# A change to a kernel

A Trainium2 kernel in Tile for eight cores. Each change is traced through the code before it is run; then its result is given, and at the end why.

## The reference

~~~python
import math
import jax, jax.numpy as jnp
from jax import lax
import numpy as np
D_MODEL = 1024
BATCH = 1
SEQ = 512
DEPTH = 1
HEAD_DIM = 64
N_HEADS_A = 8
N_HEADS_B = 8
WIDTH_A = N_HEADS_A * HEAD_DIM
WIDTH_B = N_HEADS_B * HEAD_DIM
ROPE_DIM = HEAD_DIM // 4
ROPE_THETA = 500000.0
IDX_HEADS = 8
IDX_DIM = 64
TOPK_MAX = 256
BLOCK_Q = 128
D_FF = 4 * D_MODEL
EPS = 1e-6
IN_SPLITS = (WIDTH_A, WIDTH_A, WIDTH_A,
             WIDTH_B, WIDTH_B, WIDTH_B,
             IDX_HEADS * IDX_DIM, IDX_DIM,
             IDX_HEADS,
             D_MODEL, D_MODEL)
IN_COLS = sum(IN_SPLITS)
kernel_name = "hybrid_dsa_stickbreaking_sqrelu_block"
def rmsnorm(x, g):
    x32 = x.astype(jnp.float32)
    y = x32 * lax.rsqrt(jnp.mean(x32 * x32, axis=-1, keepdims=True) + EPS)
    return (y * g.astype(jnp.float32)).astype(x.dtype)
def rope_tables(seq_len):
    pos = jnp.arange(seq_len, dtype=jnp.float32)
    inv_freq = ROPE_THETA ** (-jnp.arange(0, ROPE_DIM, 2, dtype=jnp.float32) / ROPE_DIM)
    ang = pos[:, None] * inv_freq[None, :]
    return jnp.cos(ang), jnp.sin(ang)
def partial_rope(x, cos, sin):
    half = ROPE_DIM // 2
    x1 = x[..., :half]
    x2 = x[..., half:ROPE_DIM]
    cos = cos.astype(x.dtype)
    sin = sin.astype(x.dtype)
    return jnp.concatenate([x1 * cos - x2 * sin, x2 * cos + x1 * sin, x[..., ROPE_DIM:]], axis=-1)
def to_blocks(a, nblk):
    return a.reshape((a.shape[0], nblk, BLOCK_Q) + a.shape[2:]).swapaxes(0, 1)
def from_blocks(a):
    a = a.swapaxes(0, 1)
    return a.reshape((a.shape[0], a.shape[1] * a.shape[2]) + a.shape[3:])
def token_mixers(q_a, k_a, v_a, q_b, k_b, v_b, q_i, k_i, w_i):
    L = q_a.shape[1]
    nblk = L // BLOCK_Q
    topk = min(TOPK_MAX, L // 4)
    f32 = jnp.float32
    key_pos = jnp.arange(L, dtype=jnp.int32)
    scale = HEAD_DIM ** -0.5
    idx_scale = (IDX_DIM ** -0.5) * (IDX_HEADS ** -0.5)
    def block_fn(args):
        qa, qi, wi, qb, t0 = args
        t = t0 + jnp.arange(BLOCK_Q, dtype=jnp.int32)
        rel = jax.nn.relu(jnp.einsum('bqhd,bsd->bqhs', qi, k_i).astype(f32))
        isc = jnp.einsum('bqhs,bqh->bqs', rel, wi.astype(f32)) * idx_scale
        causal = key_pos[None, :] <= t[:, None]
        isc = jnp.where(causal[None], isc, -jnp.inf)
        _, sel = lax.top_k(isc, topk)
        valid = sel <= t[None, :, None]
        kg = jax.vmap(lambda kb, ib: kb[ib])(k_a, sel)
        vg = jax.vmap(lambda vb, ib: vb[ib])(v_a, sel)
        logit = jnp.einsum('bqhd,bqkhd->bqhk', qa, kg).astype(f32) * scale
        logit = jnp.where(valid[:, :, None, :], logit, -jnp.inf)
        p = jax.nn.softmax(logit, axis=-1).astype(vg.dtype)
        oa = jnp.einsum('bqhk,bqkhd->bqhd', p, vg)
        z = jnp.einsum('bqhd,bshd->bhqs', qb, k_b).astype(f32) * scale
        strict = (key_pos[None, :] < t[:, None])[None, None]
        log_1mb = jnp.where(strict, jax.nn.log_sigmoid(-z), 0.0)
        after = lax.cumsum(log_1mb, axis=3, reverse=True) - log_1mb
        att = jnp.where(strict, jnp.exp(jax.nn.log_sigmoid(z) + after), 0.0)
        ob = jnp.einsum('bhqs,bshd->bqhd', att.astype(v_b.dtype), v_b)
        return oa, ob
    starts = jnp.arange(nblk, dtype=jnp.int32) * BLOCK_Q
    oa, ob = lax.map(block_fn, (to_blocks(q_a, nblk), to_blocks(q_i, nblk),
                                to_blocks(w_i, nblk), to_blocks(q_b, nblk), starts))
    return from_blocks(oa), from_blocks(ob)
def setup_float32(seed: int = 0) -> dict:
    key = jax.random.key(0)
    ks = jax.random.split(key, 16)
    f32 = jnp.float32
    nrm = lambda k, shape, fan_in: jax.random.normal(k, shape, f32) * (fan_in ** -0.5)
    gain = lambda k: 1.0 + 0.05 * jax.random.normal(k, (DEPTH, D_MODEL), f32)
    return {
        "x": jax.random.normal(ks[0], (BATCH, SEQ, D_MODEL), f32),
        "c": jax.random.normal(ks[1], (BATCH, D_MODEL), f32),
        "w_ada": nrm(ks[2], (DEPTH, D_MODEL, 6 * D_MODEL), D_MODEL),
        "b_ada": 0.01 * jax.random.normal(ks[3], (DEPTH, 6 * D_MODEL), f32),
        "g_pre_mix": gain(ks[4]),
        "w_in": nrm(ks[5], (DEPTH, D_MODEL, IN_COLS), D_MODEL),
        "w_up_a": nrm(ks[6], (DEPTH, WIDTH_A, D_MODEL), WIDTH_A),
        "w_up_b": nrm(ks[7], (DEPTH, WIDTH_B, D_MODEL), WIDTH_B),
        "w_out": nrm(ks[8], (DEPTH, D_MODEL, D_MODEL), D_MODEL),
        "g_post_mix": gain(ks[9]),
        "g_pre_ffn": gain(ks[10]),
        "w_ff1": nrm(ks[11], (DEPTH, D_MODEL, D_FF), D_MODEL),
        "w_ff2": nrm(ks[12], (DEPTH, D_FF, D_MODEL), D_FF),
        "g_post_ffn": gain(ks[13]),
    }
def reference_float32(x, c, w_ada, b_ada, g_pre_mix, w_in, w_up_a, w_up_b, w_out, g_post_mix,
              g_pre_ffn, w_ff1, w_ff2, g_post_ffn):
    B, L, D = x.shape
    cos, sin = rope_tables(L)
    cos_h, sin_h = cos[:, None, :], sin[:, None, :]
    split_at = list(np.cumsum(IN_SPLITS)[:-1])
    for l in range(DEPTH):
        mod = jax.nn.silu(c) @ w_ada[l] + b_ada[l]
        sh1, sc1, ga1, sh2, sc2, ga2 = [m[:, None, :] for m in jnp.split(mod, 6, axis=-1)]
        h = rmsnorm(x, g_pre_mix[l]) * (1.0 + sc1) + sh1
        proj = h @ w_in[l]
        qa, ka, va, qb, kb, vb, qi, ki, wi, gate_a, gate_b = jnp.split(proj, split_at, axis=-1)
        heads = lambda t, n: t.reshape(B, L, n, HEAD_DIM)
        qa = partial_rope(heads(qa, N_HEADS_A), cos_h, sin_h)
        ka = partial_rope(heads(ka, N_HEADS_A), cos_h, sin_h)
        va = heads(va, N_HEADS_A)
        qb, kb, vb = heads(qb, N_HEADS_B), heads(kb, N_HEADS_B), heads(vb, N_HEADS_B)
        qi = partial_rope(qi.reshape(B, L, IDX_HEADS, IDX_DIM), cos_h, sin_h)
        ki = partial_rope(ki, cos, sin)
        oa, ob = token_mixers(qa, ka, va, qb, kb, vb, qi, ki, wi)
        ya = oa.reshape(B, L, WIDTH_A) @ w_up_a[l]
        yb = ob.reshape(B, L, WIDTH_B) @ w_up_b[l]
        merged = jax.nn.sigmoid(gate_a) * ya + jax.nn.sigmoid(gate_b) * yb
        y = merged @ w_out[l]
        x = x + ga1 * rmsnorm(y, g_post_mix[l])
        h = rmsnorm(x, g_pre_ffn[l]) * (1.0 + sc2) + sh2
        u = jax.nn.relu(h @ w_ff1[l])
        y = (u * u) @ w_ff2[l]
        x = x + ga2 * rmsnorm(y, g_post_ffn[l])
    return x
_drawn_inputs = setup_float32
def setup_float32(seed=0):
    import zlib
    import numpy as np
    out = dict(_drawn_inputs(seed))
    spreads = {}
    factors = {'b_ada': 2.92}
    for name, (base, spread) in spreads.items():
        noise = np.random.default_rng([zlib.crc32(name.encode()), seed]).standard_normal(out[name].shape)
        drawn = base * np.exp(spread * noise) if base else spread * noise
        out[name] = __import__('jax').numpy.asarray(drawn.astype(out[name].dtype))
    for name, factor in factors.items():
        out[name] = (out[name] * factor).astype(out[name].dtype)
    return out
def setup_inputs():
    return {k: jnp.asarray(v).astype(jnp.bfloat16) for k, v in setup_float32(0).items()}
def reference(**inputs):
    out = reference_float32(**{k: v.astype(jnp.float32) for k, v in inputs.items()})
    return jax.tree.map(lambda v: v.astype(jnp.bfloat16), out)
~~~

## The kernel

This version passes the check below. Parts that the changes do not touch are left out, as marked.

~~~python
import numpy as np
import ml_dtypes
import concourse.bass as bass
import concourse.tile as tile
from concourse import mybir
AF = mybir.ActivationFunctionType
OP = mybir.AluOpType
AX = mybir.AxisListType
BF = mybir.dt.bfloat16
F32 = mybir.dt.float32
RG = [list(range(8))]
EPS = 1e-6
NEG = -1e30
bf16 = ml_dtypes.bfloat16
def input_shard_spec():
    R = ("core_a", "core_b", "hbm")
    return {
        "c": (None, R),
        "w_ada": (None, R, None),
        "w_ff1": (None, None, R),
        "w_ff2": (None, R, None),
    }
def _tables():
# ... lines 24 to 27 left out
    cs = np.zeros((128, 512))
    cs[0:64] = 1.0
    cs[0:8] = cos.T
    cs[8:16] = cos.T
    cs[64:72] = -sin.T
    cs[72:80] = sin.T
    rows = np.concatenate([cos, cos, -sin, sin], axis=1).astype(np.float32)
    k = np.arange(512)
    cm = np.where(k[None, :] <= k[:, None], 0.0, NEG)
# ... lines 37 to 41 left out
    strict = np.where(p[None, :] > p[:, None], 0.0, NEG)
    pack = np.concatenate([np.eye(128), d0, d1, ntri, nones, strict], axis=1)
    return cs.astype(bf16), rows, cm.astype(bf16), pack.astype(bf16), (d0 + d1).astype(np.float32)
def kernel(tc, ins, outs):
# ... lines 46 to 51 left out
    pack_d = nc.inline_tensor(pack_np, name="tbl_pack")
    dsum_d = nc.inline_tensor(dsum_np, name="tbl_dsum")
    x_d = ins["x"][0]
    win_d = ins["w_in"][0]
    ET = mybir.EngineType
    chain = []
    def dep(a, b, why):
        tc.add_manual_dep(
            a.ins, b.ins.name,
# ... lines 61 to 63 left out
    def load(dst, src, after=None):
        i = nc.sync.dma_start(out=dst, in_=src)
        if after is not None:
            dep(i, after, "pace")
        if len(chain) >= 2:
            dep(i, chain[-2], "pace")
        chain.append(i)
        return i
    def coll(o, i, kind, pat, stream):
        with tc.collective(replica_groups=RG, shared_outs=[o], sems=1, stream=stream) as cc:
            (r,) = cc.sems
            n = cc.remote_dma_broadcast_einops(o, i, remote_sem=r, **{kind: pat})
            cc.wait_inc(r, n, acquire=[o])
    def kslices(src):
        return src.rearrange("(k p) c -> p k c", p=128)
    with tc.sbuf_pool(name="sb", bufs=1) as sb:
        cur_pool = [sb]
        def T(shape, dt, name, **kw):
            return cur_pool[0].tile(shape, dt, name=name, **kw)
        def M(shape, dt, name, **kw):
            return sb.tile(shape, dt, name=name, **kw)
        sb1_cm = tc.sbuf_pool(name="sb1", bufs=1)
        sb1 = sb1_cm.__enter__()
        nc.scalar.preload_act_table_set("natural_log_exp_and_others")
        pid = nc.sync.partition_id()
        r64 = pid * 64
        pidv = nc.vector.partition_id()
        craw = M([128, 1], BF, "craw")
        nc.scalar.dma_start(out=craw[:], in_=ins["c"][0].rearrange("(p o) -> p o", o=1))
# ... lines 93 to 109 stand in the diff
        load_wq(0)
        cs = M([128, 512], BF, "cs")
        rows = M([64, 32], F32, "rows")
        cm = M([128, 256], BF, "cm")
# ... lines 114 to 126 stand in the diff
        with tc.psum_pool(name="p1", bufs=1) as p1, tc.manual_schedule(engines={ET.PE, ET.Activation, ET.DVE}):
            pwarm = p1.tile([128, 512], F32, name="pwarm")
            def dummy(n):
                for _ in range(n):
                    nc.tensor.matmul(pwarm[:], warm[:, 0:128], warm[:], start=True, stop=True)
            cden = M([128, 1], F32, "cden")
            nc.scalar.activation(cden[:], craw[:], AF.Exp, scale=-1.0)
            nc.vector.tensor_scalar(cden[:], cden[:], 1.0, None, op0=OP.add)
            nc.vector.reciprocal(cden[:], cden[:])
            nc.vector.tensor_tensor(silu[:], craw[:], cden[:], op=OP.mult)
            ss = M([128, 4], F32, "ss")
            nc.vector.memset(ss[:], 1.0)
            rstd = M([128, 4], F32, "rstd")
            junk = sb1.tile([128, 1024], BF, name="junk")
            junk2 = sb1.tile([128, 1024], BF, name="junk2")
            xn = [sb1.tile([128, 1024], BF, name=f"xn{i}") for i in range(4)]
            tpb = [p1.tile([128, 2, 512], BF, name=f"tpb{i}") for i in range(4)]
            pmod = p1.tile([128, 16], F32, name="pmod")
            pvec = p1.tile([128, 128], BF, name="pvec")
            pm = M([128, 16], F32, "pm")
            pmg = M([128, 8, 16], F32, "pmg")
            def sumsq(i):
                if i % 2 == 0:
                    nc.scalar.activation(junk[:], xt[i][:], AF.Square, accum_out=ss[:, i:i + 1])
                else:
                    nc.vector.scalar_tensor_tensor(junk2[:], xt[i][:], 1.0, xt[i][:], op0=OP.mult, op1=OP.mult, accum_out=ss[:, i:i + 1])
            def norm(i):
                nc.scalar.activation(rstd[:, i:i + 1], ss[:, i:i + 1], AF.Ln, scale=1.0 / 1024, bias=eps[:])
                nc.scalar.activation(rstd[:, i:i + 1], rstd[:, i:i + 1], AF.Exp, scale=-0.5)
                nc.vector.tensor_scalar(xn[i][:], xt[i][:], rstd[:, i:i + 1], None, op0=OP.mult)
            def xpose(i):
                for d in range(8):
                    nc.tensor.transpose(tpb[d // 2][:, d % 2, 128 * i:128 * i + 128], xn[i][:, 128 * d:128 * d + 128], ident)
            dummy(10)
            sumsq(0)
# ... lines 162 to 202 stand in the diff
        load(wvv[:, :, 0:64], kslices(win_d[:, bass.ds(r64 + 1024, 64)]))
        load(wvv[:, :, 64:128], kslices(win_d[:, bass.ds(r64 + 2560, 64)]))
# ... lines 205 to 223 stand in the diff
            load(wupa[:, 2 * i:2 * i + 2, :], kslices(ins["w_up_a"][0][256 * i:256 * i + 256, :]))
        wout = M([128, 8, 1024], BF, "wout")
        for i in range(4):
            load(wout[:, 2 * i:2 * i + 2, :], kslices(ins["w_out"][0][256 * i:256 * i + 256, :]))
        xr = M([128, 512], BF, "xr")
        for h in range(2):
            load(xr[64 * h:64 * h + 64, :], x_d[bass.ds(r64, 64), 512 * h:512 * h + 512])
        wf1 = M([128, 8, 512], BF, "wf1")
        for i in range(2):
            load(wf1[:, 4 * i:4 * i + 4, :], kslices(ins["w_ff1"][0][512 * i:512 * i + 512, :]))
        wf2 = M([128, 4, 1024], BF, "wf2")
        for i in range(2):
            load(wf2[:, 2 * i:2 * i + 2, :], kslices(ins["w_ff2"][0][256 * i:256 * i + 256, :]))
        sb2_cm = tc.sbuf_pool(name="sb2", bufs=1, reuse_waits="tile")
        cur_pool[0] = sb2_cm.__enter__()
        p2_cm = tc.psum_pool(name="p2", bufs=1, reuse_waits="tile")
        p2 = p2_cm.__enter__()
        def bank(tag, bufs, dt=F32):
            return p2.tile([128, 512 if dt == F32 else 1024], dt, name="bank" + tag + ("b" if dt == BF else ""), tag=tag, bufs=bufs)
        W_ = lambda dt=F32: bank("w", 3, dt)
        Z_ = lambda: bank("z", 4)
        A_ = lambda: bank("a", 1)
        ms = tc.manual_schedule(engines={ET.PE, ET.Activation, ET.DVE, ET.Pool})
        ms.__enter__()
# ... lines 248 to 256 stand in the diff
            nc.gpsimd.tensor_copy(wki[:, a:b, 72:80], wq[:, a:b, 512:520])
        nc.gpsimd.tensor_copy(wka[:, :, 64:72], wka[:, :, 8:16])
        nc.gpsimd.tensor_copy(wka[:, :, 72:80], wka[:, :, 0:8])
        def q_matmul(w):
            pq = W_()
            for k in range(8):
                nc.tensor.matmul(pq[0:64, :], hTo[:, k, :], w[:, k, 0:512], start=(k == 0), stop=(k == 7))
            return pq
        def rope(q, src, eng, name):
            cosb = rows[:, 0:16].unsqueeze(1).to_broadcast([64, 8, 16])
            t1 = T([64, 8, 16], F32, name + "_t1")
            t2 = T([64, 8, 16], F32, name + "_t2")
            eng.tensor_tensor(t1[:], src[:, :, 0:16], cosb, op=OP.mult)
            eng.tensor_tensor(t2[:, :, 0:8], src[:, :, 8:16], rows[:, 16:24].unsqueeze(1).to_broadcast([64, 8, 8]), op=OP.mult)
            eng.tensor_tensor(t2[:, :, 8:16], src[:, :, 0:8], rows[:, 24:32].unsqueeze(1).to_broadcast([64, 8, 8]), op=OP.mult)
            for e in range(2):
                eng.tensor_tensor(q[:, :, e, 0:16], t1[:], t2[:], op=OP.add)
        def q_transpose(q):
            pt = W_(BF)
            for h in range(8):
                nc.tensor.transpose(pt[:, 64 * h:64 * h + 64], q[:, h, :, :].rearrange("p e d -> p (e d)"), ident[0:64, 0:64])
            return pt
        pk = W_()
        proj(pk[:], wki)
        kki = T([128, 512], BF, "kki")
        nc.vector.tensor_tensor(kki[:], pk[:], cs[:], op=OP.mult)
        pw = W_()
        for k in range(8):
            for e in range(2):
                nc.tensor.matmul(pw[64 * e:64 * e + 64, 0:8], hTo[:, k, :], wq[:, k, 576:584], start=(k == 0), stop=(k == 7), skip_group_check=True)
        wsc = T([128, 8], F32, "wsc")
        nc.scalar.copy(wsc[:], pw[:, 0:8])
        pq = q_matmul(wq)
        dgw = T([128, 4, 128], BF, "dgw")
        for h in range(4):
            nc.vector.tensor_scalar(dgw[:, h, :], ident, wsc[:, 4 + h:5 + h], None, op0=OP.mult)
        qi = T([64, 8, 2, 64], BF, "qi")
        pv = pq[0:64, :].rearrange("p (h d) -> p h d", h=8)
        rope(qi, pv, nc.vector, "qi")
        nc.scalar.activation(qi[:, :, :, 16:64], pv[:, :, 16:64].unsqueeze(2).to_broadcast([64, 8, 2, 48]), AF.Copy)
        pka = W_()
        proj(pka[:], wka)
        pt = q_transpose(qi)
        qdi = T([128, 8, 64], BF, "qdi")
# ... lines 301 to 306 stand in the diff
            for hh in range(2):
                h = 2 * g + hh
                nc.tensor.matmul(ps[0:64, 256 * hh:256 * hh + 256], qdi[:, h, :], kki[:, 0:256], start=True, stop=True, skip_group_check=True)
                nc.tensor.matmul(ps[64:128, 256 * hh:256 * hh + 256], qdi[:, h, :], kki[:, 256:512], start=True, stop=True, skip_group_check=True)
            pss.append((g, ps))
        for g, ps in pss:
            if g >= 2:
                nc.scalar.activation(rel[:, 2 * g:2 * g + 2, :].rearrange("p a b -> p (a b)"), ps[:], AF.Relu)
            else:
                for hh in range(2):
                    h = 2 * g + hh
                    nc.vector.tensor_scalar(rel[:, h, :], ps[:, 256 * hh:256 * hh + 256], 0.0, wsc[:, h:h + 1], op0=OP.max, op1=OP.mult)
        pacc = A_()
        nc.tensor.matmul(pacc[:, 0:256], ident, cm[:], start=True, stop=False)
        order = (4, 5, 0, 1, 6, 7, 2, 3)
        for h in order:
# ... lines 323 to 338 stand in the diff
        vb = T([128, 4, 64], BF, "vb")
        pvv = W_()
        for t in range(4):
            for k in range(8):
                nc.tensor.matmul(pvv[:, 128 * t:128 * t + 128], hT[:, k, 128 * t:128 * t + 128], wvv[:, k, :], start=(k == 0), stop=(k == 7))
        pvw = pvv[:].rearrange("p (t c) -> p t c", t=4)
        nc.scalar.copy(va[:], pvw[:, :, 0:64])
        nc.scalar.copy(vb[:], pvw[:, :, 64:128])
        vag = T([128, 8, 4, 64], BF, "vag")
        coll(vag[:], va[:], "repeat", "R p t c -> S p R t c", "va")
        pqk = W_()
        proj(pqk[:], wqkb)
        qb = T([64, 512], BF, "qb")
# ... lines 352 to 357 stand in the diff
        for j in range(3, -1, -1):
            W = 512 - 128 * j
            pz[j] = Z_()
            nc.tensor.matmul(pz[j][:, 0:W], kb[:, 128 * j:128 * j + 128], qb[:, 128 * j:512], start=True, stop=False, skip_group_check=True)
            nc.tensor.matmul(pz[j][:, 0:128], ident, strict, start=False, stop=True, skip_group_check=True)
        pg = []
        eg = T([128, 2, 512], F32, "eg")
        sg = T([128, 2, 512], BF, "sg")
        for w in (wga, wgb):
            t = W_()
            proj(t[:], w)
            pg.append(t)
        zs = {}
        zc = {}
        for j in range(3, -1, -1):
            W = 512 - 128 * j
            zs[j] = T([128, W], F32, f"zs{j}")
            zc[j] = T([128, W], F32, f"zc{j}")
            sp[j] = T([128, W], BF, f"sp{j}")
            nc.scalar.activation(zc[j][:], pz[j][:, 0:W], AF.Abs)
            nc.scalar.activation(zs[j][:], pz[j][:, 0:W], AF.Relu)
            nc.scalar.activation(zc[j][:], zc[j][:], AF.Exp, scale=-1.0)
            nc.scalar.activation(zc[j][:], zc[j][:], AF.Ln, bias=1.0)
# ... lines 381 to 393 stand in the diff
            for jj in range(j + 1, 4):
                o_ = 128 * (jj - j)
# ... lines 396 to 404 stand in the diff
        ob = T([64, 512], BF, "ob")
# ... lines 406 to 415 stand in the diff
        pmb = T([128, 32], F32, "pmb")
        nc.scalar.copy(pmb[:], pmB[:, 0:32])
        pmbg = T([128, 8, 32], F32, "pmbg")
        coll(pmbg[:], pmb[:], "repeat", "R p f -> S p R f", "mod")
        modB = M([128, 32], F32, "modB")
        r4 = T([128, 4, 32], F32, "r4")
        nc.gpsimd.tensor_tensor(r4[:], pmbg[:, 0:4, :], pmbg[:, 4:8, :], op=OP.add)
        nc.gpsimd.tensor_tensor(r4[:, 0:2, :], r4[:, 0:2, :], r4[:, 2:4, :], op=OP.add)
        nc.gpsimd.tensor_tensor(modB[:], r4[:, 0, :], r4[:, 1, :], op=OP.add)
# ... lines 425 to 465 stand in the diff
        nmx, p, sm, dg, pT = ([None] * 4 for _ in range(5))
        def soft(t):
            nmx[t] = T([128, 1], F32, f"nmx{t}")
            nc.vector.tensor_reduce(nmx[t][:], pl[t][:], axis=AX.X, op=OP.max, negate=True)
            p[t] = T([128, 512], BF, f"p{t}")
            sm[t] = T([128, 1], F32, f"sm{t}")
            nc.scalar.activation(p[t][:], pl[t][:], AF.Exp, bias=nmx[t][:], accum_out=sm[t][:])
        def back(t):
            nc.vector.reciprocal(sm[t][:], sm[t][:])
            dg[t] = T([128, 128], BF, f"dg{t}")
            nc.vector.tensor_scalar(dg[t][:], ident, sm[t][:], None, op0=OP.mult)
            ptp = W_()
            for kt in range(4):
                nc.tensor.matmul(ptp[:, 128 * kt:128 * kt + 128], p[t][:, 128 * kt:128 * kt + 128], dg[t][:], start=True, stop=True)
            return ptp
        def pv_evac(t, ptp):
            pT[t] = T([128, 4, 128], BF, f"pT{t}")
            if t in (0, 1):
                nc.scalar.copy(pT[t][:].rearrange("p a b -> p (a b)"), ptp[:])
            else:
                nc.vector.tensor_copy(pT[t][:].rearrange("p a b -> p (a b)"), ptp[:])
        def pv_mm(t, po):
            for e in range(2):
                for kt in range(4):
                    nc.tensor.matmul(po[64 * e:64 * e + 64, 64 * t:64 * t + 64], vag[:, 2 * t + e, kt, :], pT[t][:, kt, 64 * e:64 * e + 64], start=(kt == 0), stop=(kt == 3), skip_group_check=True)
        soft(0)
# ... lines 492 to 518 stand in the diff
        sb3_cm = tc.sbuf_pool(name="sb3", bufs=1, reuse_waits="tile")
        cur_pool[0] = sb3_cm.__enter__()
        p3_cm = tc.psum_pool(name="p3", bufs=1, reuse_waits="tile")
        p2 = p3_cm.__enter__()
        ms = tc.manual_schedule(engines={ET.PE, ET.Activation, ET.DVE, ET.Pool})
        ms.__enter__()
        py = bank("y", 1)
        for k in range(8):
            for h in range(2):
                nc.tensor.matmul(py[64 * h:64 * h + 64, :], mT[:, k, :], wout[:, k, 512 * h:512 * h + 512], start=(k == 0), stop=(k == 7), skip_group_check=True)
        sq = T([128, 512], BF, "sq")
        def row_rstd(src, name):
            a = T([128, 1], F32, name + "_ss")
            nc.scalar.activation(sq[:], src, AF.Square, accum_out=a[:])
            pb = bank("s", 1)
            nc.tensor.matmul(pb[:, 0:1], dsum[:], a[:], start=True, stop=True)
            r = T([128, 1], F32, name + "_r")
            nc.scalar.activation(r[:], pb[:, 0:1], AF.Ln, scale=1.0 / 1024, bias=eps[:])
            nc.scalar.activation(r[:], r[:], AF.Exp, scale=-0.5)
# ... lines 538 to 540 left out
        nc.vector.scalar_tensor_tensor(x1[:], py[:], r1[:], G[0][:], op0=OP.mult, op1=OP.mult)
        nc.vector.tensor_tensor(x1[:], x1[:], xr[:], op=OP.add)
        r2 = row_rstd(x1[:], "n2")
        hn = T([128, 512], BF, "hn")
        nc.vector.tensor_scalar(hn[:], x1[:], r2[:], None, op0=OP.mult)
        h2 = T([128, 8, 64], BF, "h2")
        pth = [bank("t", 2, BF) for _ in range(2)]
        for j in range(4):
            nc.tensor.transpose(pth[j % 2][:, 128 * (j // 2):128 * (j // 2) + 128], hn[:, 128 * j:128 * j + 128], ident)
        for j in range(4):
            for h in range(2):
                dt = 4 * h + j
                src = pth[j % 2][:, 128 * (j // 2) + 64 * h:128 * (j // 2) + 64 * h + 64]
                if j % 2 == 0:
                    nc.vector.tensor_scalar(h2[:, dt, :], src, s2[:, dt:dt + 1], modB[:, 8 + dt:9 + dt], op0=OP.mult, op1=OP.add)
                else:
                    nc.scalar.activation(h2[:, dt, :], src, AF.Identity, scale=s2[:, dt:dt + 1], bias=modB[:, 8 + dt:9 + dt])
        hg = T([128, 8, 8, 64], BF, "hg")
        coll(hg[:], h2[:], "repeat", "R p t f -> S p R t f", "h2")
        u2 = T([128, 4, 512], BF, "u2")
        ur = T([128, 4, 512], BF, "ur")
        for c in range(4):
# ... lines 563 to 566 left out
            nc.vector.tensor_tensor(u2[:, c, :], ur[:, c, :], ur[:, c, :], op=OP.mult)
        zr = []
        for j in range(4):
            zsend = T([128, 2, 512], BF, f"zsend{j}")
            for h in range(2):
# ... lines 572 to 575 left out
                if h == 0:
                    nc.scalar.copy(zsend[:, h, :], pzz[:])
# ... lines 578 to 580 left out
            coll(z[:], zsend[:], "rearrange", "R p t (S f) -> S p R t f", f"z{j}")
            zr.append(z)
        pf = bank("y", 1)
        for j in range(4):
            for r in range(8):
                nc.tensor.matmul(pf[:, 128 * j:128 * j + 128], zr[j][:, r, :, :], ident, start=(r == 0), stop=(r == 7))
        r3 = row_rstd(pf[:], "n3")
        yf = T([128, 512], F32, "yf")
        nc.vector.scalar_tensor_tensor(yf[:], pf[:], r3[:], G[1][:], op0=OP.mult, op1=OP.mult)
        ob16 = T([128, 512], BF, "ob16")
        nc.vector.tensor_tensor(ob16[:], yf[:], x1[:], op=OP.add)
        og = T([128, 8, 512], BF, "og")
        coll(og[:], ob16[:], "repeat", "R p f -> S p R f", "og")
# ... lines 594 to 599 left out
~~~

## The check

Each version is built for the chip and then run in the instruction-level simulator with its race detector on. The run must end, and the outputs must be finite and agree with the reference within bounds. A version can fail by a data race, a semaphore race, a deadlock, NaN or inf, wrong values, a read of memory that it has not written, or a refusal by the build. The simulator fills memory that was never written with NaN and refuses most reads of bytes that still belong to an earlier tile. Tile gives a tile its slot at its first write; tiles of one tag take their slots in the order in which the code first writes them, while other ready work may be reordered; a deadlock over slots is found when the kernel is built.

## Change 1, to the kernel above

~~~diff
--- before.py
+++ after.py
@@ -93,17 +93,19 @@
         xt = [sb1.tile([128, 1024], BF, name=f"xt{i}") for i in range(4)]
         wadaA = sb1.tile([128, 2048], BF, name="wadaA")
         pack = M([128, 6, 128], BF, "pack")
-        for i in range(3):
+        nc.sync.dma_start(out=xt[0][:], in_=x_d[0:128, :])
+        nc.scalar.dma_start(out=pack[:, 0, :], in_=pack_d[:, 0:128])
+        for i in range(1, 4):
             nc.sync.dma_start(out=xt[i][:], in_=x_d[128 * i:128 * i + 128, :])
-        nc.scalar.dma_start(out=pack[:], in_=pack_d[:, :].rearrange("p (a c) -> p a c", a=6))
         nc.sync.dma_start(out=wadaA[:], in_=ins["w_ada"][0][:, 0:2048])
-        nc.sync.dma_start(out=xt[3][:], in_=x_d[384:512, :])
         ident, d0, d1, ntri, nones, strict = (pack[:, i, :] for i in range(6))
-        vecr = M([128, 128], BF, "vecr")
-        nc.vector.memset(vecr[:], 0.0)
-        nc.gpsimd.dma_start(out=vecr[0:48, :], in_=ins["b_ada"][0].rearrange("(a c) -> a c", c=128))
-        for i, nm in enumerate(("g_pre_mix", "g_post_mix", "g_pre_ffn", "g_post_ffn")):
-            nc.gpsimd.dma_start(out=vecr[48 + 8 * i:56 + 8 * i, :], in_=ins[nm][0].rearrange("(a c) -> a c", c=128))
+        vecr = [M([64, 128], BF, f"vecr{i}") for i in range(2)]
+        for v in vecr:
+            nc.vector.memset(v[:], 0.0)
+        b_ada = ins["b_ada"][0].rearrange("(a c) -> a c", c=128)
+        nc.gpsimd.dma_start(out=vecr[0][0:48, :], in_=b_ada)
+        for t, o_, nm in ((0, 48, "g_pre_mix"), (1, 0, "g_post_mix"), (1, 8, "g_pre_ffn"), (1, 16, "g_post_ffn")):
+            nc.gpsimd.dma_start(out=vecr[t][o_:o_ + 8, :], in_=ins[nm][0].rearrange("(a c) -> a c", c=128))
         wq = M([128, 8, 584], BF, "wq")
         def load_wq(i, after=None):
             return load(wq[:, 2 * i:2 * i + 2, :], kslices(win_d[256 * i:256 * i + 256, 3072:3656]), after)
@@ -114,13 +116,15 @@
         dsum = M([128, 128], F32, "dsum")
         eps = M([128, 1], F32, "eps")
         warm = M([128, 512], BF, "warm")
-        neg1 = M([128, 1], F32, "neg1")
         nc.gpsimd.memset(warm[:], 0.0)
         nc.vector.memset(eps[:], EPS)
-        nc.gpsimd.memset(neg1[:], -1.0)
+        wki = M([128, 8, 128], BF, "wki")
+        wka = M([128, 8, 128], BF, "wka")
+        nc.gpsimd.memset(wki[:, :, 80:128], 0.0)
+        nc.gpsimd.memset(wka[:, :, 80:128], 0.0)
         hT = M([128, 8, 512], BF, "hT")
         hTo = M([128, 8, 64], BF, "hTo")
-        vecs = M([128, 80], F32, "vecs")
+        vecs = M([128, 88], F32, "vecs")
         modA = M([128, 16], F32, "modA")
         s1 = M([128, 8], F32, "s1")
         silu = M([128, 1], BF, "silu")
@@ -162,41 +166,39 @@
             sumsq(1)
             norm(0)
             sumsq(2)
+            sumsq(3)
             norm(1)
             xpose(0)
-            nc.tensor.transpose(pvec[:], vecr[:], ident)
+            norm(2)
+            xpose(1)
             for m in range(16):
                 nc.tensor.matmul(pmod[:, m:m + 1], wadaA[:, 128 * m:128 * m + 128], silu[:], start=True, stop=True)
             nc.scalar.copy(pm[:], pmod[:])
             coll(pmg[:], pm[:], "repeat", "R p f -> S p R f", "mod")
-            xpose(1)
-            sumsq(3)
-            norm(2)
+            norm(3)
             xpose(2)
-            norm(3)
+            for t in range(2):
+                nc.tensor.transpose(pvec[:, 64 * t:64 * t + 64], vecr[t][:], ident[0:64, 0:64])
             xpose(3)
             dummy(3)
-            nc.vector.tensor_copy(vecs[:], pvec[:, 0:80])
+            nc.vector.tensor_copy(vecs[:], pvec[:, 0:88])
             red = nc.vector.tensor_reduce(modA[:], pmg[:].rearrange("p r f -> p f r"), axis=AX.X, op=OP.add)
             nc.vector.tensor_tensor(modA[:], modA[:], vecs[:, 0:16], op=OP.add)
             nc.vector.scalar_tensor_tensor(s1[:], modA[:, 8:16], 1.0, vecs[:, 48:56], op0=OP.add, op1=OP.mult)
-            for b in range(4):
-                for dd in range(2):
-                    d = 2 * b + dd
-                    if b % 2 == 0:
-                        nc.scalar.activation(hT[:, d, :], tpb[b][:, dd, :], AF.Identity, scale=s1[:, d:d + 1], bias=modA[:, d:d + 1])
-                    else:
-                        nc.vector.tensor_scalar(hT[:, d, :], tpb[b][:, dd, :], s1[:, d:d + 1], modA[:, d:d + 1], op0=OP.mult, op1=OP.add)
+            for d in (0, 4, 1):
+                nc.scalar.activation(hT[:, d, :], tpb[d // 2][:, d % 2, :], AF.Identity, scale=s1[:, d:d + 1], bias=modA[:, d:d + 1])
+            for d in (2, 3, 6, 7, 5):
+                nc.vector.tensor_scalar(hT[:, d, :], tpb[d // 2][:, d % 2, :], s1[:, d:d + 1], modA[:, d:d + 1], op0=OP.mult, op1=OP.add)
             nc.vector.tensor_copy(hTo[:, 0:4, :], hT[:, 0:4, bass.ds(pidv * 64, 64)])
             nc.vector.tensor_copy(hTo[:, 4:8, :], hT[:, 4:8, bass.ds(pidv * 64, 64)])
         sb1_cm.__exit__(None, None, None)
         load_wq(1)
-        load_wq(2, red)
+        load_wq(2)
         load_wq(3)
         nc.sync.dma_start(out=cs[:], in_=cs_d[:, :])
         nc.sync.dma_start(out=rows[:], in_=rows_d[bass.ds(r64, 64), :])
-        wka = M([128, 8, 128], BF, "wka")
         load(wka[:, :, 0:64], kslices(win_d[:, bass.ds(r64 + 512, 64)]))
+        nc.sync.dma_start(out=pack[:, 1:6, :], in_=pack_d[:, 128:768].rearrange("p (a c) -> p a c", a=5))
         for h in range(2):
             nc.sync.dma_start(out=cm[64 * h:64 * h + 64, :], in_=cm_d[bass.ds(r64, 64), 256 * h:256 * h + 256])
         wvv = M([128, 8, 128], BF, "wvv")
@@ -205,19 +207,19 @@
         wqkb = M([128, 8, 128], BF, "wqkb")
         load(wqkb[:, :, 0:64], kslices(win_d[:, bass.ds(r64 + 1536, 64)]))
         load(wqkb[:, :, 64:128], kslices(win_d[:, bass.ds(r64 + 2048, 64)]))
+        wqa = M([128, 8, 512], BF, "wqa")
+        for i in range(2):
+            load(wqa[:, 4 * i:4 * i + 4, :], kslices(win_d[512 * i:512 * i + 512, 0:512]))
         wga = M([128, 8, 128], BF, "wga")
         load(wga[:], kslices(win_d[:, bass.ds(pid * 128 + 3656, 128)]))
         wgb = M([128, 8, 128], BF, "wgb")
         load(wgb[:], kslices(win_d[:, bass.ds(pid * 128 + 4680, 128)]))
-        wqa = M([128, 8, 512], BF, "wqa")
+        wadaB = M([128, 4096], BF, "wadaB")
         for i in range(2):
-            load(wqa[:, 4 * i:4 * i + 4, :], kslices(win_d[512 * i:512 * i + 512, 0:512]))
+            load(wadaB[:, 2048 * i:2048 * i + 2048], ins["w_ada"][0][:, 2048 + 2048 * i:4096 + 2048 * i])
         wupb = M([64, 8, 1024], BF, "wupb")
         for i in range(2):
             load(wupb[:, 4 * i:4 * i + 4, :], ins["w_up_b"][0][256 * i:256 * i + 256, :].rearrange("(k p) c -> p k c", p=64))
-        wadaB = M([128, 4096], BF, "wadaB")
-        for i in range(2):
-            load(wadaB[:, 2048 * i:2048 * i + 2048], ins["w_ada"][0][:, 2048 + 2048 * i:4096 + 2048 * i])
         nc.sync.dma_start(out=dsum[:], in_=dsum_d[:, :])
         wupa = M([128, 4, 1024], BF, "wupa")
         for i in range(2):
@@ -248,9 +250,6 @@
         def proj(dst, w, n=8):
             for k in range(8):
                 nc.tensor.matmul(dst, w[:, k, :], hT[:, k, :], start=(k == 0), stop=(k == 7))
-        wki = T([128, 8, 128], BF, "wki")
-        nc.gpsimd.memset(wki[:, :, 80:128], 0.0)
-        nc.gpsimd.memset(wka[:, :, 80:128], 0.0)
         for a, b in ((0, 4), (4, 8)):
             nc.gpsimd.tensor_copy(wki[:, a:b, 0:64], wq[:, a:b, 512:576])
             nc.gpsimd.tensor_copy(wki[:, a:b, 64:72], wq[:, a:b, 520:528])
@@ -301,6 +300,7 @@
         nc.vector.tensor_copy(qdi[:].rearrange("p h r -> p (h r)"), pt[:, 0:512])
         rel = T([128, 8, 256], BF, "rel")
         kka = T([128, 512], BF, "kka")
+        nc.vector.tensor_tensor(kka[:], pka[:], cs[:], op=OP.mult)
         pss = []
         for g in (2, 0, 3, 1):
             ps = Z_()
@@ -323,16 +323,29 @@
             nc.tensor.matmul(pacc[:, 0:256], dgw[:, h - 4, :] if h >= 4 else ident, rel[:, h, :], start=False, stop=(h == order[-1]))
         S0 = T([128, 256], F32, "S0")
         nc.vector.tensor_copy(S0[:], pacc[:, 0:256])
-        nc.vector.tensor_tensor(kka[:], pka[:], cs[:], op=OP.mult)
         SA = T([128, 256], F32, "SA")
         SB = T([128, 256], F32, "SB")
         L = T([128, 128], F32, "L")
         cur, nxt = S0, SA
+        Lsw = T([128, 128], F32, "Lsw")
+        def swap(i, h):
+            if i >= 0:
+                nc.vector.tensor_copy(Lsw[64 * h:64 * h + 64, 8 * i:8 * i + 8], L[64 - 64 * h:128 - 64 * h, 8 * i:8 * i + 8])
         for i in range(16):
             nc.vector.max(out=L[:, 8 * i:8 * i + 8], in_=cur[:])
+            swap(i - 1, 0)
             if i < 15:
                 nc.vector.match_replace(out=nxt[:], in_to_replace=L[:, 8 * i:8 * i + 8], in_values=cur[:], imm_value=-3e38)
                 cur, nxt = nxt, (SB if nxt is SA else SA)
+            swap(i - 1, 1)
+        swap(15, 0)
+        swap(15, 1)
+        Lm = T([128, 128], F32, "Lm")
+        nc.vector.scalar_tensor_tensor(Lm[:], L[:], -9e29, Lsw[:, ::-1], op0=OP.max, op1=OP.max)
+        thr = T([128, 1], F32, "thr")
+        nc.vector.tensor_reduce(thr[:], Lm[:], axis=AX.X, op=OP.min)
+        mb = T([128, 256], BF, "mb")
+        nc.vector.tensor_scalar(mb[:], S0[:], thr[:], NEG, op0=OP.is_lt, op1=OP.mult)
         kkg = T([128, 8, 512], BF, "kkg")
         coll(kkg[:], kka[:], "repeat", "R p f -> S p R f", "ka")
         va = T([128, 4, 64], BF, "va")
@@ -352,6 +365,13 @@
         kb = T([64, 512], BF, "kb")
         nc.scalar.activation(qb[:], pqk[0:64, :], AF.Copy, scale=0.125)
         nc.scalar.copy(kb[:], pqk[64:128, :])
+        pqa = q_matmul(wqa)
+        qa = T([64, 8, 2, 64], BF, "qa")
+        qaf = T([64, 8, 64], F32, "qaf")
+        nc.scalar.activation(qaf[:].rearrange("p h d -> p (h d)"), pqa[0:64, :], AF.Copy, scale=0.125)
+        rope(qa, qaf, nc.gpsimd, "qa")
+        for e in range(2):
+            nc.gpsimd.tensor_copy(qa[:, :, e, 16:64], qaf[:, :, 16:64])
         pz = [None] * 4
         sp = [None] * 4
         att = [None] * 4
@@ -381,13 +401,9 @@
             nc.gpsimd.tensor_tensor(sp[j][:], zc[j][:], zs[j][:], op=OP.add)
         for g in range(2):
             nc.scalar.activation(eg[:, g, :], pg[g][:], AF.Exp, scale=-1.0)
-        pqa = q_matmul(wqa)
-        qa = T([64, 8, 2, 64], BF, "qa")
-        qaf = T([64, 8, 64], F32, "qaf")
-        nc.scalar.activation(qaf[:].rearrange("p h d -> p (h d)"), pqa[0:64, :], AF.Copy, scale=0.125)
-        rope(qa, qaf, nc.gpsimd, "qa")
-        for e in range(2):
-            nc.gpsimd.tensor_copy(qa[:, :, e, 16:64], qaf[:, :, 16:64])
+        pta = q_transpose(qa)
+        qda = T([128, 8, 64], BF, "qda")
+        nc.scalar.activation(eg[:], eg[:], AF.Ln, bias=1.0)
         for j in range(3, -1, -1):
             W = 512 - 128 * j
             nc.tensor.matmul(pz[j][:, 0:W], ntri, sp[j][:], start=False, stop=(j == 3), skip_group_check=True)
@@ -396,9 +412,10 @@
                 nc.tensor.matmul(pz[j][:, o_:W], nones, sp[jj][:], start=False, stop=(jj == 3), skip_group_check=True)
             att[j] = T([128, W], BF, f"att{j}")
             nc.scalar.activation(att[j][:], pz[j][:, 0:W], AF.Exp)
-        pta = q_transpose(qa)
-        qda = T([128, 8, 64], BF, "qda")
         nc.scalar.copy(qda[:].rearrange("p h r -> p (h r)"), pta[:, 0:512])
+        nc.scalar.activation(sg[:], eg[:], AF.Exp, scale=-1.0)
+        gg = M([128, 8, 2, 64], BF, "gg")
+        coll(gg[:], sg[:], "rearrange", "R p g (S f) -> S p R g f", "gg")
         pob = A_()
         for j in range(4):
             nc.tensor.matmul(pob[0:64, 128 * j:512], vb[:, j, :], att[j][:], start=(j == 0), stop=(j == 3), skip_group_check=True)
@@ -406,10 +423,6 @@
         nc.scalar.copy(ob[:], pob[0:64, :])
         obg = T([64, 8, 64], BF, "obg")
         coll(obg[:], ob[:].rearrange("p (s f) -> p s f", s=8), "rearrange", "R p S f -> S p R f", "ob")
-        nc.gpsimd.tensor_scalar(eg[:], eg[:], 1.0, None, op0=OP.add)
-        nc.gpsimd.tensor_tensor(sg[:], eg[:], neg1[:].unsqueeze(1).to_broadcast([128, 2, 512]), op=OP.pow)
-        gg = M([128, 8, 2, 64], BF, "gg")
-        coll(gg[:], sg[:], "rearrange", "R p g (S f) -> S p R g f", "gg")
         pmB = W_()
         for m in range(32):
             nc.tensor.matmul(pmB[:, m:m + 1], wadaB[:, 128 * m:128 * m + 128], silu[:], start=True, stop=True)
@@ -425,41 +438,23 @@
         nc.gpsimd.tensor_tensor(modB[:], modB[:], vecs[:, 16:48], op=OP.add)
         s2 = M([128, 8], F32, "s2")
         nc.gpsimd.tensor_scalar(s2[:], modB[:, 16:24], 1.0, None, op0=OP.add)
-        nc.gpsimd.tensor_tensor(s2[:], s2[:], vecs[:, 64:72], op=OP.mult)
+        nc.gpsimd.tensor_tensor(s2[:], s2[:], vecs[:, 72:80], op=OP.mult)
         gcol = M([128, 16], BF, "gcol")
-        nc.gpsimd.tensor_tensor(gcol[:, 0:8], modB[:, 0:8], vecs[:, 56:64], op=OP.mult)
-        nc.gpsimd.tensor_tensor(gcol[:, 8:16], modB[:, 24:32], vecs[:, 72:80], op=OP.mult)
-        pyb = A_()
-        for ct in range(8):
-            for h in range(8):
-                nc.tensor.matmul(pyb[:, 64 * ct:64 * ct + 64], wupb[:, h, 128 * ct:128 * ct + 128], obg[:, h, :], start=(h == 0), stop=(h == 7))
-        G = []
-        for q in range(2):
-            pgm = W_()
-            for h in range(2):
-                for j in range(4):
-                    cc = 8 * q + 4 * h + j
-                    nc.tensor.matmul(pgm[64 * h:64 * h + 64, 128 * j:128 * j + 128], gcol[:, cc:cc + 1].to_broadcast([128, 64]), ident, start=True, stop=True)
-            Gt = M([128, 512], F32, f"G{q}")
-            nc.scalar.copy(Gt[:], pgm[:])
-            G.append(Gt)
+        nc.gpsimd.tensor_tensor(gcol[:, 0:8], modB[:, 0:8], vecs[:, 64:72], op=OP.mult)
+        nc.gpsimd.tensor_tensor(gcol[:, 8:16], modB[:, 24:32], vecs[:, 80:88], op=OP.mult)
+        def dummy2(n):
+            t = W_()
+            for _ in range(n):
+                nc.tensor.matmul(t[:], warm[:, 0:128], warm[:], start=True, stop=True)
         pl = []
         for t in range(4):
             p_ = Z_()
             for e in range(2):
                 nc.tensor.matmul(p_[64 * e:64 * e + 64, :], qda[:, 2 * t + e, :], kkg[:, 2 * t + e, :], start=True, stop=False, skip_group_check=True)
             pl.append(p_)
-        Lsw = T([128, 128], F32, "Lsw")
-        nc.scalar.copy(Lsw[0:64, :], L[64:128, :])
-        nc.scalar.copy(Lsw[64:128, :], L[0:64, :])
-        Lm = T([128, 128], F32, "Lm")
-        nc.vector.scalar_tensor_tensor(Lm[:], L[:], -9e29, Lsw[:, ::-1], op0=OP.max, op1=OP.max)
-        thr = T([128, 1], F32, "thr")
-        nc.vector.tensor_reduce(thr[:], Lm[:], axis=AX.X, op=OP.min)
-        mb = T([128, 256], BF, "mb")
-        nc.vector.tensor_scalar(mb[:], S0[:], thr[:], NEG, op0=OP.is_lt, op1=OP.mult)
+        dummy2(16)
         oT = M([128, 4, 64], BF, "oT")
-        tb = M([128, 8, 64], F32, "tb")
+        tb = M([128, 8, 64], BF, "tb")
         for t in range(4):
             nc.tensor.matmul(pl[t][:, 0:256], d0, mb[:], start=False, stop=False, skip_group_check=True)
             nc.tensor.matmul(pl[t][:, 256:512], d1, mb[:], start=False, stop=True, skip_group_check=True)
@@ -492,27 +487,47 @@
         soft(1)
         b0 = back(0)
         soft(2)
+        dummy2(1)
         b1 = back(1)
         pv_evac(0, b0)
         soft(3)
+        dummy2(1)
         b2 = back(2)
         pv_evac(1, b1)
+        pyb = A_()
+        for ct in range(8):
+            for h in range(8):
+                nc.tensor.matmul(pyb[:, 64 * ct:64 * ct + 64], wupb[:, h, 128 * ct:128 * ct + 128], obg[:, h, :], start=(h == 0), stop=(h == 7))
         b3 = back(3)
         pv_evac(2, b2)
-        nc.vector.tensor_tensor(tb[:], pyb[:].rearrange("p (c r) -> p c r", c=8), gg[:, :, 1, :], op=OP.mult)
         pv_evac(3, b3)
-        po = A_()
+        po = Z_()
         for t in range(4):
             pv_mm(t, po)
         nc.vector.tensor_copy(oT[:].rearrange("p a b -> p (a b)"), po[:, 0:256])
-        pya = W_()
-        for ct in range(8):
-            for t in range(4):
-                nc.tensor.matmul(pya[:, 64 * ct:64 * ct + 64], wupa[:, t, 128 * ct:128 * ct + 128], oT[:, t, :], start=(t == 0), stop=(t == 3))
-        ta = M([128, 8, 64], F32, "ta")
+        nc.vector.tensor_tensor(tb[:], pyb[:].rearrange("p (c r) -> p c r", c=8), gg[:, :, 1, :], op=OP.mult)
+        G = []
+        for q in range(2):
+            pgm = W_()
+            for h in range(2):
+                for j in range(4):
+                    cc = 8 * q + 4 * h + j
+                    nc.tensor.matmul(pgm[64 * h:64 * h + 64, 128 * j:128 * j + 128], gcol[:, cc:cc + 1].to_broadcast([128, 64]), ident, start=True, stop=True)
+            Gt = M([128, 512], F32, f"G{q}")
+            nc.scalar.copy(Gt[:], pgm[:])
+            G.append(Gt)
+        pya = [Z_() for _ in range(2)]
         mT = M([128, 8, 64], BF, "mT")
-        nc.vector.tensor_tensor(ta[:], pya[:].rearrange("p (c r) -> p c r", c=8), gg[:, :, 0, :], op=OP.mult)
-        nc.vector.tensor_tensor(mT[:], ta[:], tb[:], op=OP.add)
+        for q in range(2):
+            for c in range(4):
+                ct = 4 * q + c
+                for t in range(4):
+                    nc.tensor.matmul(pya[q][:, 64 * c:64 * c + 64], wupa[:, t, 128 * ct:128 * ct + 128], oT[:, t, :], start=(t == 0), stop=(t == 3))
+        ta = M([128, 8, 64], BF, "ta")
+        for q in range(2):
+            nc.vector.tensor_tensor(ta[:, 4 * q:4 * q + 4, :], pya[q][:, 0:256].rearrange("p (c r) -> p c r", c=4), gg[:, 4 * q:4 * q + 4, 0, :], op=OP.mult)
+            nc.vector.tensor_tensor(mT[:, 4 * q:4 * q + 4, :], ta[:, 4 * q:4 * q + 4, :], tb[:, 4 * q:4 * q + 4, :], op=OP.add)
+        dummy2(3)
         ms.__exit__(None, None, None)
         p2_cm.__exit__(None, None, None)
         sb2_cm.__exit__(None, None, None)
~~~

### Trace

**1. The diff in order.**
- Loads: xt[0] comes first. `pack[:, 0, :]` loads alone on the scalar queue and `pack[:, 1:6, :]` later on sync. `vecr` becomes two [64,128] tiles.
- `neg1` is removed. `wki` and `wka` become `M` tiles with early memsets. `vecs` grows to 88 columns.
- Phase 1: norm, transpose and `pvec` order; `hT` evacuation split by d.
- `load_wq(2)` loses its pacing edge on `red`. Order of the wqa, wadaB and wupb loads.
- `kka` moves earlier. The swap copies into `Lsw`, `Lm`, `thr` and `mb` move to just after the max loop.
- `pqa`/`qa` and `pta` move earlier. The sigmoid becomes Ln and Exp on ScalarE. The `gg` collective precedes `ob`.
- `vecs` offsets change; `dummy2` is added in tag w; `pyb` and `G` move; `po` and `pya` go to tag z; `ta` and `tb` become BF.

**2. Does every constant still arrive under the right name?** `pack_d[:, 0:128]` is `np.eye(128)`, which is `ident`. Columns 128:768 are 640 = 5×128, so d0, d1, ntri, nones and strict land in pack[:, 1..5]. Their readers (`strict` for pz, `ntri`, `nones`, d0/d1 for pl) come later in the code, so the tracked write precedes them. Phase 1 and `dgw` use only `ident`.

**3. Do the `vecs` offsets agree?** vecr[0] rows 0:48 are b_ada and 48:56 g_pre_mix; 56:64 stay zero from the memset. vecr[1] rows 0:8, 8:16, 16:24 are post_mix, pre_ffn, post_ffn. The transposes go to `pvec[:, 64 * t:64 * t + 64]`, so columns are 48:56 pre_mix, 64:72 post_mix, 72:80 pre_ffn, 80:88 post_ffn. The readers use 0:16 for modA, 48:56 for s1, 72:80 for s2, 64:72 and 80:88 for gcol, 16:48 for modB. All match. Input [64,128] with `ident[0:64, 0:64]` gives [128,64], which is legal, and all 88 columns read are written.

**4. Can phase 1 stall or collide?** PE order is dummy, xpose(0), xpose(1), pmod, xpose(2), pvec, xpose(3). ScalarE runs sumsq 0, norm 0, sumsq 2, norm 1, norm 2, the pm copy, norm 3. VectorE runs sumsq 1, xn0, sumsq 3, xn1, xn2, xn3. Every wait points to an earlier item.

The new split reads `tpb[2]` from two engines: d=4 on ScalarE, d=5 on VectorE. One tile is 2×512×2 = 2048 bytes, a whole bank, and the Trainium skill's PSUM page says even two reads collide there. Is it ordered? Both accesses are to one Tile tensor, and the bank-level tracker serialises a same-bank pair of two engines. d=4 is traced first, so VectorE's d=5 waits on it, with no reverse edge. The other three banks stay with one engine each. `hTo` follows all eight writes.

**5. wki, wka, neg1, pacing.** The memsets of columns 80:128 precede the copies of 0:80 (wki), and of 64:80 after the 0:64 load (wka). All 128 columns are written before `proj`. `wki` adds 2048 bytes to sb and leaves sb2; ta and tb give back 2048; vecr and vecs add under 300. No printed line reads `neg1` any more. `red` was only a pacing edge; wq's data dependence remains.

**6. Tag w, three slots, run by hand.** pk, pw and pq take the three slots; above each later tile the code has the last access of the tile three before it: for pka that is kki; for pt wsc; for pvv rope and qi; for pqk `kka`, which VectorE now does before `rel`; for pqa qdi; for pg0 va and vb; for pg1 qb and kb; for pta qaf; for pmB the first eg Exp; for dummy2(16) the second; for b0 the qda copy; for the first dummy2(1) pmb; for b1 the matmuls of dummy2(16); for the second dummy2(1) `pv_evac(0, b0)`, traced just above it; for b2 the matmul of the first dummy2(1); for b3 pv_evac(1); for pgm the matmul of the second dummy2(1), then pv_evac(2); for the last dummy2 pv_evac(3). Every needed release is earlier in the code and does not depend on the new tile. A tile without a reader is released by its own matmuls.

**7. Tags z and a.** z: four ps, four pz, four pl, then po on pl[0]'s slot (after soft(0)'s Exp) and pya on the slots of pl[1] and pl[2]. All softs are traced before. a: pacc, then pob after S0, then pyb after the ob copy. `po` no longer takes the slot of pyb, so reading pyb after oT closes no cycle.

**8. Cross-engine order in the middle.** GpSimd now does rope(qa) before the sp sums. It needs qaf (ScalarE, right after kb), which needs pqa (PE, after pqk and before pz). PE's pta waits for qa and comes before the ntri matmuls, which wait for sp; GpSimd yields both in that order. ScalarE: eg Exp, Ln, att Exp, qda, sg, ob. att waits for PE, PE waits for GpSimd, and GpSimd waits on the earlier zc and zs. No cycle appears. Rope operands are SBUF, so GpSimd touches no PSUM.

**9. Collectives.** Does moving `gg` ahead of `ob` let a core wait on a peer that waits on it? All cores run the same code, the streams differ in name, and sg depends on no peer data beyond hT. Slot reuse under remote writes rests on the collective's ready signals, and that helper is unchanged.

**10. Swap and threshold.** At i=0 swap(-1) does nothing; i=8 copies columns 56:64 in both halves; i=15 copies 112:120, and swap(15, ·) copies 120:128. h=0 puts L[64:128] into Lsw[0:64]; h=1 the reverse. That is the old content, all written before `Lm`. Single-input copies with starts 0 and 64 are legal, and `Lm` has both inputs at partition 0. S0 is never overwritten, since the first nxt is SA.

**11. Arithmetic of the rest.** exp(-ln(1+exp(-x))) is the sigmoid; the ScalarE page puts exp and ln in one set, already preloaded. eg is F32. pya[q] covers ct 4q..4q+3 at columns 64c, read as 0:256 with gg and tb sliced 4q:4q+4: correct. Each `pya` group finishes before the next start in its bank. BF ta and tb add a rounding of about 2⁻⁹, no larger in kind than mT's own. `warm` and silu are still live.

**12. Weighing.** No fault was found. The riskiest new access is the bank of tpb[2] shared by ScalarE d=4 and VectorE d=5, closed by both going through one tile with d=4 traced first. Next come the dummy tiles in tag w, which have no reader and are released by their own matmuls. The forecast is that it passes; the remaining risk lies in left-out lines and tolerance.

Verdict before the run: it passes the check (chance of passing: 86 in 100).

### Result

The version passed the check.

## Why change 1 passed

A near version gave wrong values:

~~~text
AssertionError: relative error 5.112012e-01 > 2e-2
assert 0.5112011639257746 < 0.02
~~~

From that version to this one (the hunks that bear on the fault; 6 others are left out):

~~~diff
--- before.py
+++ after.py
@@ -117,11 +117,13 @@
         eps = M([128, 1], F32, "eps")
         warm = M([128, 512], BF, "warm")
-        neg1 = M([128, 1], F32, "neg1")
         nc.gpsimd.memset(warm[:], 0.0)
         nc.vector.memset(eps[:], EPS)
-        nc.gpsimd.memset(neg1[:], -1.0)
+        wki = M([128, 8, 128], BF, "wki")
+        wka = M([128, 8, 128], BF, "wka")
+        nc.gpsimd.memset(wki[:, :, 80:128], 0.0)
+        nc.gpsimd.memset(wka[:, :, 80:128], 0.0)
         hT = M([128, 8, 512], BF, "hT")
         hTo = M([128, 8, 64], BF, "hTo")
-        vecs = M([128, 80], F32, "vecs")
+        vecs = M([128, 88], F32, "vecs")
         modA = M([128, 16], F32, "modA")
         s1 = M([128, 8], F32, "s1")
@@ -176,28 +177,25 @@
             coll(pmg[:], pm[:], "repeat", "R p f -> S p R f", "mod")
             norm(3)
+            xpose(2)
             for t in range(2):
                 nc.tensor.transpose(pvec[:, 64 * t:64 * t + 64], vecr[t][:], ident[0:64, 0:64])
             xpose(3)
             dummy(3)
-            nc.vector.tensor_copy(vecs[:], pvec[:, 0:80])
+            nc.vector.tensor_copy(vecs[:], pvec[:, 0:88])
             red = nc.vector.tensor_reduce(modA[:], pmg[:].rearrange("p r f -> p f r"), axis=AX.X, op=OP.add)
             nc.vector.tensor_tensor(modA[:], modA[:], vecs[:, 0:16], op=OP.add)
             nc.vector.scalar_tensor_tensor(s1[:], modA[:, 8:16], 1.0, vecs[:, 48:56], op0=OP.add, op1=OP.mult)
-            for b in range(4):
-                for dd in range(2):
-                    d = 2 * b + dd
-                    if b % 2 == 0:
-                        nc.scalar.activation(hT[:, d, :], tpb[b][:, dd, :], AF.Identity, scale=s1[:, d:d + 1], bias=modA[:, d:d + 1])
-                    else:
-                        nc.vector.tensor_scalar(hT[:, d, :], tpb[b][:, dd, :], s1[:, d:d + 1], modA[:, d:d + 1], op0=OP.mult, op1=OP.add)
+            for d in (0, 4, 1):
+                nc.scalar.activation(hT[:, d, :], tpb[d // 2][:, d % 2, :], AF.Identity, scale=s1[:, d:d + 1], bias=modA[:, d:d + 1])
+            for d in (2, 3, 6, 7, 5):
+                nc.vector.tensor_scalar(hT[:, d, :], tpb[d // 2][:, d % 2, :], s1[:, d:d + 1], modA[:, d:d + 1], op0=OP.mult, op1=OP.add)
             nc.vector.tensor_copy(hTo[:, 0:4, :], hT[:, 0:4, bass.ds(pidv * 64, 64)])
             nc.vector.tensor_copy(hTo[:, 4:8, :], hT[:, 4:8, bass.ds(pidv * 64, 64)])
         sb1_cm.__exit__(None, None, None)
         load_wq(1)
-        load_wq(2, red)
+        load_wq(2)
         load_wq(3)
         nc.sync.dma_start(out=cs[:], in_=cs_d[:, :])
         nc.sync.dma_start(out=rows[:], in_=rows_d[bass.ds(r64, 64), :])
-        wka = M([128, 8, 128], BF, "wka")
         load(wka[:, :, 0:64], kslices(win_d[:, bass.ds(r64 + 512, 64)]))
         nc.sync.dma_start(out=pack[:, 1:6, :], in_=pack_d[:, 128:768].rearrange("p (a c) -> p a c", a=5))
@@ -444,22 +439,8 @@
         s2 = M([128, 8], F32, "s2")
         nc.gpsimd.tensor_scalar(s2[:], modB[:, 16:24], 1.0, None, op0=OP.add)
-        nc.gpsimd.tensor_tensor(s2[:], s2[:], vecs[:, 64:72], op=OP.mult)
+        nc.gpsimd.tensor_tensor(s2[:], s2[:], vecs[:, 72:80], op=OP.mult)
         gcol = M([128, 16], BF, "gcol")
-        nc.gpsimd.tensor_tensor(gcol[:, 0:8], modB[:, 0:8], vecs[:, 56:64], op=OP.mult)
-        nc.gpsimd.tensor_tensor(gcol[:, 8:16], modB[:, 24:32], vecs[:, 72:80], op=OP.mult)
-        pyb = A_()
-        for ct in range(8):
-            for h in range(8):
-                nc.tensor.matmul(pyb[:, 64 * ct:64 * ct + 64], wupb[:, h, 128 * ct:128 * ct + 128], obg[:, h, :], start=(h == 0), stop=(h == 7))
-        G = []
-        for q in range(2):
-            pgm = W_()
-            for h in range(2):
-                for j in range(4):
-                    cc = 8 * q + 4 * h + j
-                    nc.tensor.matmul(pgm[64 * h:64 * h + 64, 128 * j:128 * j + 128], gcol[:, cc:cc + 1].to_broadcast([128, 64]), ident, start=True, stop=True)
-            Gt = M([128, 512], F32, f"G{q}")
-            nc.scalar.copy(Gt[:], pgm[:])
-            G.append(Gt)
+        nc.gpsimd.tensor_tensor(gcol[:, 0:8], modB[:, 0:8], vecs[:, 64:72], op=OP.mult)
+        nc.gpsimd.tensor_tensor(gcol[:, 8:16], modB[:, 24:32], vecs[:, 80:88], op=OP.mult)
         def dummy2(n):
             t = W_()
~~~

The place that could most easily break is the move of the gains inside `vecs`. Two [64,128] tiles are transposed into `pvec[:, 64 * t:64 * t + 64]`. `vecr[0]` holds b_ada in rows 0:48 and g_pre_mix in 48:56; its rows 56:64 stay zero. `vecr[1]` holds the other three gains, so they land in columns 64:72, 72:80 and 80:88.

This version keeps it right by copying `pvec[:, 0:88]` and reading 64:72 for `gcol[:, 0:8]`, 72:80 for `s2` and 80:88 for `gcol[:, 8:16]`.

The near version already had the two transposes, an unchanged context line, but copied `pvec[:, 0:80]` and read 56:64, 64:72 and 72:80. Thus `gcol[:, 0:8]` was multiplied by zeros, G[0] became zero, and `x1` kept only the residual. `s2` took g_post_mix and `gcol[:, 8:16]` took g_pre_ffn. Every read was written memory, so the only symptom is finite wrong values: `relative error 5.112012e-01`. That G[0] gives most of it is likely, since the gains are near 1; not run separately.

In the first kernel a single `vecr` put the gains at 48 + 8i, which fits the old offsets. The rule comes from the code: reader columns must equal writer rows, counted from column `64 * t` for `vecr[t]`.

On a chip. No chip run of this version is shown, and a pass in the simulator leaves that open.

The trace in hindsight. Step 3 decided it: it placed all four gains, named the zero rows 56:64 and matched each reader; recounted, 48 + 8 = 56 and 64 + 24 = 88 hold.

Step 1 is false in "`wki` and `wka` become `M` tiles": `wka` was already `M([128, 8, 128], BF, "wka")`, and only its place moved. Step 1 is also loose in saying that the swap copies move "to just after the max loop": fifteen of the sixteen pairs run inside the loop, now on VectorE instead of ScalarE, as step 10 reads them. Nothing rests on either.

Step 12 ranked the shared bank of `tpb[2]` above the gain offsets; the pass is consistent with the order that step 4 gives, but it was seen in the simulator only. The releases that steps 6 and 7 name recount correctly, and the pass shows no slot deadlock. Step 9 leaned on unprinted ready signals for slot reuse; `cc.wait_inc` here holds no engine, so the wait for the arrivals of `gg` holds back this core's later accesses of `gg`, not `ob`.

To carry over. When a packed table of small vectors is split into tiles and transposed, recompute each vector's column from its tile and row, and compare every reader's slice and the width of the copy, since zeroed padding gives no error.
